# A change to a kernel

A Trainium2 kernel in raw Bass. Each change is traced through the code before it is run; then its result is given, and at the end why.

## The inputs

From the reference program:

~~~python
D_MODEL = 1024
BATCH = 1
SEQ = 256
DEPTH = 2
DEC_BATCH = 1
DEC_SEQ = 32
PAST_LEN = 256
CHUNK = 64
BLOCK = 16
GLA_HEADS = 4
GLA_DK = 48
GLA_DV = 96
GLA_GATE_RANK = 16
GLA_TAU = 16.0
HG_HEADS = 4
HG_DK = 64
HG_DV = 96
RG_WIDTH = 256
RG_BLOCKS = 4
RG_BLOCK_DIM = RG_WIDTH // RG_BLOCKS
RG_CONV = 4
RG_C = 8.0
MIX_WIDTH = GLA_HEADS * GLA_DV + HG_HEADS * HG_DV + RG_WIDTH
MEM_LEN = 256
XA_HEADS = 4
XA_DH = D_MODEL // XA_HEADS
D_FF = 2816
N_EXPERTS = 8
TOP_K = 2
N_DENSE = (DEPTH + 1) // 2
N_MOE = DEPTH // 2
EPS = 1e-6
IN_SIZES = (GLA_HEADS * GLA_DK, GLA_HEADS * GLA_DK, GLA_HEADS * GLA_DV, GLA_HEADS * GLA_DV, GLA_GATE_RANK,
            HG_HEADS * HG_DK, HG_HEADS * HG_DK, HG_HEADS * HG_DV, HG_HEADS * HG_DV,
            RG_WIDTH, RG_WIDTH)
IN_WIDTH = sum(IN_SIZES)
kernel_name = 'hymba_gla_hgrn2_rglru_stream_step'
~~~

The reference program's inputs, by name, type and shape:

~~~text
x_prompt: float32 [1, 256, 1024]
x_sample: float32 [1, 32, 1024]
state_gla: float32 [2, 1, 4, 48, 96]
state_hgrn: float32 [2, 1, 4, 64, 96]
state_rglru: float32 [2, 1, 256]
state_conv: float32 [2, 1, 3, 256]
cache_mem_k: float32 [2, 1, 256, 4, 256]
cache_mem_v: float32 [2, 1, 256, 4, 256]
mem_prompt: float32 [1, 256, 1024]
norm_mix: float32 [2, 1024]
norm_xattn: float32 [2, 1024]
norm_ffn: float32 [2, 1024]
norm_mem: float32 [2, 1024]
norm_final: float32 [1024]
w_in: float32 [2, 1024, 2960]
gla_wa2: float32 [2, 16, 192]
gla_ba: float32 [2, 192]
gla_onorm: float32 [2, 384]
hg_lb: float32 [2, 256]
hg_onorm: float32 [2, 384]
rg_conv_w: float32 [2, 4, 256]
rg_conv_b: float32 [2, 256]
rg_wr: float32 [2, 4, 64, 64]
rg_br: float32 [2, 256]
rg_wi: float32 [2, 4, 64, 64]
rg_bi: float32 [2, 256]
rg_lambda: float32 [2, 256]
w_out: float32 [2, 1024, 1024]
xa_wq: float32 [2, 1024, 1024]
xa_wk: float32 [2, 1024, 1024]
xa_wv: float32 [2, 1024, 1024]
xa_wo: float32 [2, 1024, 1024]
ffd_w1: float32 [1, 1024, 2816]
ffd_w3: float32 [1, 1024, 2816]
ffd_w2: float32 [1, 2816, 1024]
moe_router: float32 [1, 1024, 8]
moe_w1: float32 [1, 8, 1024, 2816]
moe_w3: float32 [1, 8, 1024, 2816]
moe_w2: float32 [1, 8, 2816, 1024]
~~~

## The kernel

This version passes the check below. Parts that the changes do not touch are left out, as marked.

~~~python
from contextlib import ExitStack
import numpy as np
import concourse.bass as bass
from concourse import mybir
F32 = mybir.dt.float32
F32R = mybir.dt.float32r
I32 = mybir.dt.int32
U32 = mybir.dt.uint32
ALU = mybir.AluOpType
ACT = mybir.ActivationFunctionType
AX = mybir.AxisListType
P = 128
D = 1024
KD = D // P
TP, TS = 256, 32
T = TP + TS
TILES = [(0, 128), (128, 128), (256, 32)]
LAYERS = 2
DK_G, DK_H, DV = 48, 64, 96
HEADS = 8
# ... lines 21 to 24 left out
MEM = 256
DFF = 2816
FT = DFF // P
STEPS = FT // 2
NE = 8
EPS = 1e-6
CH = 32
# ... lines 32 to 37 left out
SLOT = 2048
RING = 11
DSLOTS = 3
UNITS_E = 3 * STEPS
SPLITS = 3
WIDE = DFF // 512
# ... lines 44 to 53 left out
def dense_units():
    units = []
# ... lines 56 to 104 left out
def layer_program(nc, x_prompt, x_sample, state_gla, state_hgrn, state_rglru, state_conv, cache_mem_k, cache_mem_v,
# ... lines 106 to 110 left out
    units = dense_units()
    at = {}
    rows_y = nc.dram_tensor("moe_rows", [2 * T + C, D], F32, kind="Internal").ap()
    with ExitStack() as ctx:
# ... lines 115 to 117 left out
        def over(name, shape, offset, dt=F32R):
            return nc.alloc_sbuf_tensor_at(name, shape, dt, offset=offset)
        def sem(name):
            return ctx.enter_context(nc.semaphore(name))
        def view(base, off, *dims):
            n = int(np.prod(dims))
            flat = base[:, off:off + n]
            if len(dims) == 1:
                return flat
            names = " ".join("abcd"[i] for i in range(len(dims)))
            return flat.rearrange(f"p ({names}) -> p {names}", **{"abcd"[i]: dims[i] for i in range(1, len(dims))})
        ring = sb("ring", [P, RING * SLOT])
# ... lines 130 to 135 left out
        low = sb("low", [P, 9792])
# ... lines 137 to 156 left out
        ps = ctx.enter_context(nc.psum_tensor("ps", [P, 8, 512], F32))
        UP = DSLOTS * SLOT
# ... lines 159 to 175 left out
        pt = view(ring, UP + 11008, 8, T)
        prob = view(ring, UP + 13312, 3, 4, MEM)
        xtok = view(ring, UP, 3, D)
        mtok = view(ring, UP + 6912, 2, D)
        msq = view(ring, UP + 8960, D)
        stage = view(ring, UP + 6144, P)
        stage2 = view(ring, UP + 6272, P)
        prod = view(ring, UP + 12672, 2, T)
        v_tok = view(low, 0, 3, HEADS * DV)
        o_t = view(low, 2304, HEADS, T)
        a_comp = view(low, 2304, 2, 3, 4, CH)
        kd_tok = view(low, 2304 + 768, 3, 512)
        gate = view(low, 4608, HEADS, T)
        la = view(low, 6912, 2, T)
# ... lines 190 to 222 left out
        hg_hi = over("hg_hi", [P, KD, C], at["low"] + 4 * 3072)
        hg_lo = over("hg_lo", [P, KD, C], at["low"] + 4 * 3840)
        a_hi = over("a_hi", [P, 4, C], at["low"] + 4 * 8256)
        a_lo = over("a_lo", [P, 4, C], at["low"] + 4 * 8640)
        h_hi = over("h_hi", [P, KD, T], at["low"])
        xa_lo = over("xa_lo", [P, KD, T], at["hT"])
        ffn_lo = over("ffn_lo", [P, KD, T], at["ring"] + 4 * (UP + 13312))
        ox_hi = over("ox_hi", [P, KD, T], at["low"] + 4 * 2304)
        ox_lo = over("ox_lo", [P, KD, T], at["hT"])
        ff_hi = over("ff_hi", [P, FT, T], at["ring"] + 4 * UP)
        ff_lo = over("ff_lo", [P, FT, T], at["ring"] + 4 * (UP + FT * T))
        dw_hi = [over("dw_hi0", [P, SLOT], at["low"] + 4 * 4608), over("dw_hi1", [P, SLOT], at["low"] + 4 * 7488)]
        mg_hi = over("mg_hi", [P, KD, MEM], at["low"] + 4 * 7488)
# ... lines 236 to 241 stand in the diff
        y_hi = over("y_hi", [P, D], at["low"] + 4 * 3072)
        y_lo = over("y_lo", [P, D], at["low"] + 4 * 4096)
        acc01 = over("acc01", [P, 2, D], at["sq"], F32)
        acc2 = over("acc2", [P, D], at["xT"], F32)
        gain = over("gain", [P, D], at["xT"] + 4 * D, F32)
        xg = over("xg", [P, KD, T], at["kp"], F32)
        acc = [acc01[:, 0, :], acc01[:, 1, :], acc2[0:TS, :]]
        c_mix, c_xa, c_ff, c_mem, c_fin = 0, 16, 32, 48, 64
        c_lb, c_cb, c_br, c_bi, c_lam, c_cw, c_h0, c_c0 = 72, 76, 80, 84, 88, 92, 108, 112
        v_kA, v_kB, v_fb, v_sp, v_br, v_bi, v_ms = 0, 4, 8, 12, 16, 20, 24
        unit_in = [sem(f"unit_in{i}") for i in range(DSLOTS)]
# ... lines 253 to 299 left out
        qdec_ready = sem("qdec_ready")
# ... lines 301 to 307 left out
        mix_ready = sem("mix_ready")
# ... lines 309 to 336 left out
        rs_step = sem("rs_step")
        rs_ready = sem("rs_ready")
        out_ready = sem("out_ready")
        selT_ready = sem("selT_ready")
        ring_free = sem("ring_free")
# ... lines 342 to 347 stand in the diff
        h1_silu = sem("h1_silu")
        ff_hi_done = sem("ff_hi_done")
        ff_split = sem("ff_split")
        w2_half = sem("w2_half")
        kv_stored = sem("kv_stored")
# ... lines 353 to 372 left out
        for key, l, a, b in units:
            if key == "in":
                tag, m = {RX: ("rx", 2), RGT: ("rgt", 2), HF: ("hf", 2), HQ: ("hq", 2)}.get(a, (None, 0))
# ... lines 376 to 378 left out
                elif tag is None:
                    tag, m = ("v", 3) if GV <= a < GR or HI <= a < HGT else ("gate", 2)
                unit_last.append(last_of(tag, m))
            elif key in ("wk", "wv"):
                unit_last.append(last_of("kv", 2))
# ... lines 384 to 391 left out
            else:
                unit_last.append(CHUNK_NO["dn", a])
        landed, total = [], [0] * DSLOTS
        for n, (key, l, a, b) in enumerate(units):
            total[n % DSLOTS] += 32 if key == "out" else 16
# ... lines 397 to 403 stand in the diff
        NORMED = {0: 0, 3: KD, 5: 2 * KD, 6: 3 * KD}
        def unit_used(eng, n):
            key, l, a, b = units[n]
            if key == "w2" and b == 0:
                eng.wait_ge(w2_half, a + 1)
# ... lines 409 to 417 stand in the diff
        unit_of = {what: u for u, what in enumerate(of_unit)}
        up_done = {(kind, b): unit_of[kind, b, 1 if b < WIDE else 0] for kind in range(2) for b in range(BLOCKS)}
        def moe_slot(u):
            return (u + DSLOTS) % RING
        def as_kind(base, off, kind, b):
            if kind == 2:
# ... lines 424 to 426 left out
        def _(sp):
# ... lines 428 to 430 left out
            mats = {"in": w_in, "wk": xa_wk, "wv": xa_wv, "wq": xa_wq, "wo": xa_wo, "w1": ffd_w1, "w3": ffd_w3}
            qk_of = {("in", l, HF): l for l in range(LAYERS)}
            for n, (key, l, a, b) in enumerate(units):
                if n == 2:
                    sp.dma_start(mtok[:, :, :], mem_prompt[0].rearrange("(t p) d -> p t d", p=P)).then_inc(mem_in, 16)
                if (key, l, a) in qk_of:
# ... lines 437 to 440 left out
                    for i, off in enumerate((GQ, GK)):
# ... lines 442 to 445 left out
                if n >= DSLOTS:
                    unit_used(sp, n - DSLOTS)
                arrived = unit_in[n % DSLOTS]
                if key == "out":
                    sp.dma_start(slot(n, 10, P)[0:DV, 0:8, :],
                                 w_out[l][0:HEADS * DV, a:b].rearrange("(k p) n -> p k n", p=DV)).then_inc(arrived, 16)
                    sp.dma_start(slot(n, 10, P)[:, 8:10, :],
                                 w_out[l][HEADS * DV:, a:b].rearrange(by_feature, p=P)).then_inc(arrived, 16)
                elif key == "w2":
                    sp.dma_start(slot(n, STEPS, P),
                                 ffd_w2[0][STEPS * P * b:STEPS * P * (b + 1), P * a:P * a + P].rearrange(
                                     by_feature, p=P)).then_inc(arrived, 16)
                else:
                    sp.dma_start(slot(n, KD, b - a),
                                 mats[key][l][:, a:b].rearrange(by_feature, p=P)).then_inc(arrived, 16)
            def load(it, e, u, first=False):
                kind, s, half = of_unit[u]
                if u >= RING or not first:
                    sp.wait_ge(lo_done, it * UNITS_E + u - RING + 1)
                elif moe_slot(u) < DSLOTS:
# ... lines 466 to 468 left out
                dst = as_kind(ring, moe_slot(u) * SLOT, kind, s)
                if kind == 2:
                    src = moe_w2[0, bass.ds(e, 1), 256 * s:256 * s + 256, :].rearrange(
                        "e (k p) n -> p (e k) n", p=P)
                else:
                    w = moe_w3 if kind else moe_w1
                    rows_ = slice(512 * half, 512 * half + 512) if s < WIDE else slice(0, D)
                    src = w[0, bass.ds(e, 1), rows_, 512 * s:min(512 * s + 512, DFF)].rearrange(
# ... lines 477 to 497 left out
        def _(pool):
# ... lines 499 to 532 left out
            for l in range(LAYERS):
# ... lines 534 to 552 left out
                pool.wait_ge(act_emptied, emptied("kv", 16 * l + 7))
                pool.dma_start(mem_k_p[l, 0].rearrange("(t p) h d -> p t (h d)", p=P), kp[:, :, :]).then_inc(kv_stored, 16)
                def store_values():
                    pool.wait_ge(act_emptied, emptied("kv", 16 * l + 15))
# ... lines 557 to 604 left out
        def _(pe):
            state = {"c": 0, "u": 0, "m": 0}
            def mm(out, lhsT, rhs, first, last):
                return nc.tensor.matmul(out, lhsT, rhs, start=first, stop=last)
# ... lines 609 to 619 left out
            def next_unit(*dims):
                n = state["u"]
                state["u"] += 1
                pe.wait_ge(unit_in[n % DSLOTS], landed[n])
                return slot(n, *dims)
# ... lines 625 to 631 left out
            def next_split_unit(*dims):
                n, m = state["u"], state["m"]
                assert SPLIT_UNITS[m] == n
                state["u"] += 1
                state["m"] += 1
                pe.wait_ge(dw_split, m + 1)
                return view(hi_place(n, m), 0, *dims), view(dw_lo, (n % DSLOTS) * SLOT, *dims)
            def split_mm(out, xh, xl, wh, wl, first, last):
                mm(out, xh, wh, first, False)
                mm(out, xh, wl, False, False)
                return mm(out, xl, wh, False, last)
            def project_split(tag, w, m0, act_hi, act_lo, wait_tile=None):
                b = open_bank(tag)
                for k in range(KD):
                    if wait_tile is not None:
# ... lines 647 to 696 left out
            def kv_unit(j0, n):
                for j in range(j0, j0 + n):
                    if j % 2 == 0:
                        state["kvw"] = next_split_unit(KD, 256)
                    wh, wl = state["kvw"]
# ... lines 702 to 712 left out
            def turn_h(n):
                t_, g_ = TURNED[n]
                t0_, rows_ = TILES[t_]
# ... lines 716 to 721 left out
            for l in range(LAYERS):
# ... lines 723 to 792 left out
                for t, (t0, rows) in enumerate(TILES):
# ... lines 794 to 801 left out
                for c in range(NCH):
# ... lines 803 to 805 left out
                    for h in range(HEADS):
                        p0, pr = 64 * (h % 2), h // 2
                        last = mm(ps[p0:p0 + 64, 4 + c % 4, DV * pr:DV * pr + DV],
                                  kd_tok[r0:r0 + CH, tile, P * pr + p0:P * pr + p0 + 64],
                                  v_tok[r0:r0 + CH, tile, DV * h:DV * h + DV], True, True)
# ... lines 811 to 816 left out
                pe.wait_ge(qdec_ready, l + 1)
                for g in range(2):
# ... lines 819 to 821 left out
                    for h in range(4 * g, 4 * g + 4):
                        for t, (t0, rows) in enumerate(TILES):
                            mm(ps[0:DV, 4 + h % 4, t0:t0 + rows], v_tok[0:rows, t, DV * h:DV * h + DV],
                               a_full[0:rows, t, h // 2, h % 2, 0:rows], t == 0, False)
                    for c in range(NCH):
                        for h in range(4 * g, 4 * g + 4):
                            p0, pr = 64 * (h % 2), h // 2
                            s = s_all[p0:p0 + 64, c, pr, :] if c < 8 else s_init[p0:p0 + 64, pr, :]
                            last = mm(ps[0:DV, 4 + h % 4, CH * c:CH * c + CH], s, ql_t[p0:p0 + 64, pr, CH * c:CH * c + CH],
                                      False, c == NCH - 1)
                            if c == NCH - 1:
                                last.then_inc(o_ready, 1)
                for h in range(HEADS):
                    if h == 4:
                        kv_unit(13, 1)
                    pe.wait_ge(osq_ready, 8 * l + h + 1)
                    b = open_bank("oss")
# ... lines 839 to 852 stand in the diff
                        pe.wait_ge(cache_in, 32 * (l + 1))
                    for t in range(2):
                        for q4 in range(2):
                            b_ = open_bank("kt")
                            for j_ in range(4):
                                d_ = 4 * q4 + j_
# ... lines 859 to 861 left out
                for i in range(4):
                    w = next_split_unit(KD, 256)
                    for j in range(2):
                        project_split("wq", w, P * j, h_hi, xa_lo, norm_tile(3 * l + 1) if i == j == 0 else None)
# ... lines 866 to 870 left out
                def scores(t):
                    t0, rows = TILES[t]
                    keys = kts if t == 2 else ktp
                    for h in range(4):
# ... lines 875 to 879 left out
                        for j in range(2):
                            last = mm(ps[0:rows, bank, MEM * (h % 2):MEM * (h % 2) + MEM], qx[:, 2 * h + j, t0:t0 + rows],
# ... lines 882 to 900 left out
                for d in range(KD):
# ... lines 902 to 905 left out
                    for m in range(2):
                        mm(ps[:, b, 0:TP], vp[:, m, P * d:P * d + P], pt[:, 2 * h + m, 0:TP], m == 0, m == 1)
                    for m in range(2):
                        last = mm(ps[:, b, TP:T], vs[:, m, P * d:P * d + P], pt[:, 2 * h + m, TP:T], m == 0, m == 1)
# ... lines 910 to 923 left out
                if l == 0:
# ... lines 925 to 933 left out
                    for d in range(KD):
                        b = open_bank("dn")
                        for half in range(2):
                            wh, wl = next_split_unit(STEPS, P)
# ... lines 938 to 1000 left out
            def expert(it, last_one):
                def parts(kind, s, half=0):
# ... lines 1003 to 1006 left out
                def up(kind, b, half=0):
                    if kind == half == 0 and b:
                        pe.wait_ge(silu_ready, it * BLOCKS + b)
                    wh, wl = parts(kind, b, half)
# ... lines 1011 to 1024 left out
                def down(s):
# ... lines 1026 to 1028 left out
                    wh, wl = parts(2, s)
# ... lines 1030 to 1066 left out
                down(STEPS - 3)
                turn(WIDE)
                down(STEPS - 2)
                down(STEPS - 1)
# ... lines 1071 to 1074 left out
            for half in range(2):
                pe.wait_ge(y_hi_done, half + 1)
                for t, (t0, rows) in enumerate(TILES):
                    mm(ps[0:rows, (0, 4, 6)[t] + half, :], selT[0:C, t0:t0 + rows], y_hi[0:C, 512 * half:512 * half + 512],
                       True, False)
            for t, (t0, rows) in enumerate(TILES):
                for half in range(2):
                    pe.wait_ge(y_lo_done, half + 1)
                    last = mm(ps[0:rows, (0, 4, 6)[t] + half, :], selT[0:C, t0:t0 + rows],
# ... lines 1084 to 1086 left out
        def _(act):
# ... lines 1088 to 1099 left out
                return c % 4
            def f(out, in_, func, **kw):
                return nc.scalar.activation(out, in_, func, **kw)
            def unit_hi(count=1):
                for _ in range(count):
                    m = st["m"]
# ... lines 1106 to 1113 stand in the diff
                for d in range(KD):
                    unit_hi(before.get(d, 0))
                    wait_tile(d)
                    if i in SPLIT_NORM:
                        f(h_hi[:, d, :], xT[:, d, :], ACT.Copy, scale=par[:, gains + d:gains + d + 1]
                          ).then_inc(h_hi_done, 1)
                    f(sq[:, d, :], xT[:, d, :], ACT.Square).then_inc(squares_ready, 1)
                unit_hi(before.get(KD, 0))
                act.wait_ge(ssq_ready, i + 1)
                link(f(rstd[:, :], ps[:, 7, 0:T], ACT.Ln, scale=1.0 / D, bias=epsc[:, 0:1]))
                f(rstd[:, :], rstd[:, :], ACT.Exp, scale=-0.5).then_inc(rstd_ready, 1)
            def added(tag, n0):
                return lambda d: act.wait_ge(dve_emptied, emptied(tag, n0 + d))
# ... lines 1127 to 1144 left out
            act.dma_start(stage2[0:8, 0:DV], gla_onorm.rearrange("l (h v) -> (l h) v", v=DV)).then_inc(params_in, 16)
            act.dma_start(stage2[8:16, 0:DV], hg_onorm.rearrange("l (h v) -> (l h) v", v=DV)).then_inc(params_in, 16)
# ... lines 1147 to 1150 left out
            for l in range(LAYERS):
                norm(3 * l, added("dn", 0) if l else lambda d: act.wait_ge(resid_done, 1),
# ... lines 1153 to 1157 left out
                for j in range(2):
                    b = take("rx")
                    if l:
                        act.wait_ge(qdec_ready, l)
                    f(xc[:, j, 3:3 + TP], ps[:, b, 0:TP], ACT.Copy)
                    f(xc[:, j, 6 + TP:6 + TP + TS], ps[:, b, TP:T], ACT.Copy).then_inc(act_emptied, 1)
# ... lines 1164 to 1166 left out
                for j in range(2):
                    b = take("q")
                    f(q_t[:, j, :], ps[:, b, 0:T], ACT.Copy, scale=float(DK_G) ** -0.5).then_inc(act_emptied, 1)
                for j in range(2):
                    b = take("k")
                    f(k_t[:, j, :], ps[:, b, 0:T], ACT.Copy).then_inc(act_emptied, 1)
# ... lines 1173 to 1185 left out
                if l == 0:
                    for t in range(2):
                        for g in range(2):
                            b = take("mem")
                            f(memT[:, 4 * g:4 * g + 4, P * t:P * t + P],
                              ps[:, b, :].rearrange("p (j m) -> p j m", m=P), ACT.Copy).then_inc(act_emptied, 1)
# ... lines 1192 to 1198 left out
                f(gaT[0:RANK, :], ps[0:RANK, b, 0:T], ACT.Copy).then_inc(act_emptied, 1)
                def gate_copy(h):
                    b_ = take("gate")
                    f(gate[0:DV, h, :], ps[0:DV, b_, 0:T], ACT.Copy).then_inc(act_emptied, 1)
# ... lines 1203 to 1208 left out
                f(tn[:, :, :], la[:, :, :], ACT.Tanh, scale=-1.0).then_inc(tn_ready, 1)
                def value_copy(n):
                    for t, (t0, rows) in enumerate(TILES):
                        b_ = take("v")
                        f(v_tok[0:rows, t, 192 * n:192 * n + 192], ps[0:rows, b_, 0:192], ACT.Copy).then_inc(act_emptied, 1)
                def kv_copy(j0, n):
                    for j in range(j0, j0 + n):
                        b_ = take("kv")
                        dst = kp if j < 8 else vp
                        o = 256 * (j % 8 // 2)
                        f(dst[:, j % 2, o:o + 256], ps[:, b_, 0:256], ACT.Copy).then_inc(act_emptied, 1)
                        if j % 2 and j < 12:
                            unit_hi()
# ... lines 1222 to 1232 left out
                f(la[:, :, :], la[:, :, :], ACT.Exp).then_inc(beta_ready, 1)
# ... lines 1234 to 1252 left out
                f(mg_hi[:, :, :], memg[:, :, :], ACT.Copy).then_inc(mg_hi_done, 1)
                gate_copy(6)
                unit_hi()
# ... lines 1256 to 1258 left out
                unit_hi()
# ... lines 1260 to 1268 left out
                kv_copy(0, 5)
                for t, (t0, rows) in enumerate(TILES):
                    b = take("kdt")
                    f(kd_tok[0:rows, t, :], ps[0:rows, b, :], ACT.Copy).then_inc(act_emptied, 1)
                kv_copy(5, 5)
                act.wait_ge(lvl_taken, 6 * (l + 1))
                act.wait_ge(work_zeroed, l + 1)
                for blk in range(4):
                    r0 = CH * blk
                    nt = 3 if blk == 0 else 2
                    for pr in range(2):
                        for t in range(nt):
                            ins = f(a_full[r0:r0 + CH, t, :, pr, r0:r0 + CH], a_comp[r0:r0 + CH, pr, t, :, :], ACT.Copy)
                ins.then_inc(a_ready, 1)
# ... lines 1283 to 1297 stand in the diff
                    b = take("oss")
# ... lines 1299 to 1306 stand in the diff
                    act.wait_ge(mx_ready, 6 * l + 2 * t + g + 1)
                    for h in (2 * g, 2 * g + 1):
                        bank = (6 if t == 1 else 4) + h // 2
                        ins_ = f(prob[0:rows, t, h, :], ps[0:rows, bank, MEM * (h % 2):MEM * (h % 2) + MEM], ACT.Exp,
                                 scale=1.0 / 16, bias=att[0:rows, t, 4 + h:5 + h],
                                 accum_out=att[0:rows, t, 8 + h:9 + h])
                    ins_.then_inc(ex_ready, 1)
                def turn_copy(t):
                    t0, rows = TILES[t]
                    for g in range(2):
                        b_ = take("pt")
                        f(pt[:, 4 * g:4 * g + 4, t0:t0 + rows],
                          ps[:, b_, :].rearrange("p (j m) -> p j m", m=P)[:, :, 0:rows], ACT.Copy).then_inc(act_emptied, 1)
# ... lines 1320 to 1324 left out
                for d in range(KD):
                    c = CHUNK_NO["ox", 8 * l + d]
                    act.wait_ge(chunk_ready, c + 1)
                    f(ox_hi[:, d, :], ps[:, c % 4, 0:T], ACT.Copy).then_inc(h_hi_done, 1)
                if l == 0:
                    norm(2, added("wo", 0), {2: 1, 4: 1, 6: 1, 8: 1}, c_ff)
                if l == 0:
                    for step in range(STEPS):
# ... lines 1333 to 1335 left out
                        unit_hi(2)
                        for i in (2 * step, 2 * step + 1):
                            act.wait_ge(dve_emptied, emptied("h3", i))
                            f(ff_hi[:, i, :], prod[:, i % 2, :], ACT.Copy).then_inc(ff_hi_done, 1)
            def htok_copy(n):
# ... lines 1341 to 1345 left out
                f(htok[0:rows, t, 512 * g:512 * g + 512], ps[0:rows, b_, :], ACT.Copy).then_inc(act_emptied, 1)
            nc.scalar.preload_act_table_set("natural_log_exp_and_others")
            act.wait_ge(kv_stored, 16 * 2 * LAYERS)
            for d in range(KD):
                unit_hi(1 if d in (2, 4) else 0)
# ... lines 1351 to 1355 left out
                f(xg[:, d, :], xT[:, d, :], ACT.Copy, scale=par[:, gains:gains + 1]).then_inc(xg_ready, 1)
# ... lines 1357 to 1365 left out
            f(rs_tok[:, 0:2], ps[:, 4, 0:2], ACT.Copy).then_inc(rs_copied, 1)
            f(rs_tok[0:TS, 2:3], ps[0:TS, 4, 2:3], ACT.Copy).then_inc(rs_copied, 1)
            act.wait_ge(rs_copied, 2)
            act.wait_ge(act_emptied, emptied("htok", 5))
            for t, (t0, rows) in enumerate(TILES):
                f(htok[0:rows, t, :], htok[0:rows, t, :], ACT.Copy, scale=rs_tok[0:rows, t:t + 1]).then_inc(htok_ready, 1)
            def gather_hi(n):
                act.wait_ge(gathered, n)
                f(hg_hi[:, 0:5, :], ps[:, 5, 0:5 * C].rearrange("p (j m) -> p j m", m=C), ACT.Copy)
                f(hg_hi[:, 5:8, :], ps[:, 7, 0:3 * C].rearrange("p (j m) -> p j m", m=C), ACT.Copy).then_inc(hg_hi_done, 1)
            def weight_hi(it, u):
                act.wait_ge(moe_in[moe_slot(u)], it * (16 * UNITS_E // RING) + 16 * (u // RING + 1))
                act.wait_ge(w_used, it * UNITS_E + u + 1)
                f(view(w_hi, (u % SPLITS) * SLOT, SLOT), view(ring, moe_slot(u) * SLOT, SLOT),
                  ACT.Copy).then_inc(hi_done, 1)
            def expert(it, last_one):
# ... lines 1382 to 1387 left out
                def act_hi(b):
                    n = 4 if b < WIDE else 2
                    act.wait_ge(a_turned, it * BLOCKS + b + 1)
                    f(a_hi[:, 0:n, :], ps[:, 4, 0:n * C].rearrange("p (j m) -> p j m", m=C),
                      ACT.Copy).then_inc(a_hi_done, 1)
                for u in range(SPLITS, UNITS_E):
# ... lines 1394 to 1398 left out
                    if u == 5 and last_one:
                        act.wait_ge(sel_turned, 1)
                        f(selT[0:C, :], ps[0:C, 6, 0:T], ACT.Copy).then_inc(selT_ready, 1)
# ... lines 1402 to 1410 left out
            def x_copy(t):
                rows = TILES[t][1]
                for g in range(2):
# ... lines 1414 to 1416 left out
                    f(acc[t][:, 512 * g:512 * g + 512], ps[0:rows, b_, :], ACT.Copy).then_inc(act_emptied, 1)
# ... lines 1418 to 1433 left out
            for half in range(2):
                f(y_hi[0:C, 512 * half:512 * half + 512], ps[0:C, 2 + half, :], ACT.Copy).then_inc(y_hi_done, 1)
            for t, (t0, rows) in enumerate(TILES):
# ... lines 1437 to 1444 left out
        def _(dve):
# ... lines 1446 to 1457 left out
                st["c"] += 1
                return c % 4
            def unit_lo(count=1):
                for _ in range(count):
                    m = st["m"]
                    n = SPLIT_UNITS[m]
                    st["m"] += 1
                    dve.wait_ge(dw_hi_done, m + 1)
                    V.tensor_tensor(view(dw_lo, (n % DSLOTS) * SLOT, unit_words(n)), slot(n, unit_words(n)),
                                    view(hi_place(n, m), 0, unit_words(n)).bitcast(F32), ALU.subtract).then_inc(dw_split, 1)
            def add_residual(tag, before={}, split=None, scaled=False):
                def low_part(k):
                    i, gains, low_tile = split
                    dve.wait_ge(h_hi_done, H_BASE[i] + k + 1)
                    V.scalar_tensor_tensor(out=low_tile[:, k, :], in0=xT[:, k, :], scalar=par[:, gains + k:gains + k + 1],
                                           in1=h_hi[:, k, :].bitcast(F32), op0=ALU.mult, op1=ALU.subtract
                                           ).then_inc(h_split, 1)
                for d in range(KD):
                    unit_lo(before.get(d, 0))
                    b_ = take(tag)
                    if scaled:
                        link(V.tensor_tensor(prod[:, d % 2, :], ps[:, b_, 0:T], rstd[:, :], ALU.mult))
                        V.tensor_tensor(xT[:, d, :], xT[:, d, :], prod[:, d % 2, :], ALU.add).then_inc(dve_emptied, 1)
                    else:
                        V.tensor_tensor(xT[:, d, :], xT[:, d, :], ps[:, b_, 0:T], ALU.add).then_inc(dve_emptied, 1)
                    if split and d:
                        low_part(d - 1)
                if split:
                    low_part(KD - 1)
                unit_lo(before.get(KD, 0))
            def norm(i, gains):
                dve.wait_ge(rstd_ready, i + 1)
                for k in range(KD):
                    V.scalar_tensor_tensor(out=hT[:, k, :], in0=xT[:, k, :], scalar=par[:, gains + k:gains + k + 1],
                                           in1=rstd[:, :], op0=ALU.mult, op1=ALU.mult).then_inc(normed, 1)
# ... lines 1493 to 1495 left out
            for t, (t0, rows) in enumerate(TILES):
# ... lines 1497 to 1508 left out
            for l in range(LAYERS):
                norm(3 * l, c_mix + 8 * l)
                if l == 0:
# ... lines 1512 to 1514 left out
                    link(V.tensor_tensor(drv[:, 32:34], lb[:, 0:2], drv[:, 40:42], ALU.subtract))
                    link(V.tensor_tensor(drv[:, 34:36], lb[:, 2:4], drv[:, 40:42], ALU.subtract))
# ... lines 1517 to 1528 left out
                    for i, h in enumerate(LEVELS):
# ... lines 1530 to 1616 left out
                def level_e(i):
# ... lines 1618 to 1622 left out
                    V.tensor_tensor(ev[:, :, h:2 * h], bv[:, :, h:2 * h], mid, ALU.subtract).then_inc(e_ready, 1)
                def level_qk(i):
# ... lines 1625 to 1630 left out
                    ins_ = V.tensor_tensor(blocks(ql_t, 2 * h)[:, :, h:2 * h], blocks(q_t, 2 * h)[:, :, h:2 * h],
                                           ev[:, :, h:2 * h], ALU.mult)
                    ins_.then_inc(lvl_qk, 1)
                    dve.wait_ge(lvl_qk, 5 * l + i + 1)
                def level_take(idx):
                    dve.wait_ge(lvl_ready, 6 * l + idx + 1)
                    b0 = 4 if idx % 2 else 6
                    for pr in range(2):
# ... lines 1639 to 1641 left out
                        ins_ = V.copy_predicated(a_comp[0:CH, pr, 2, :, :],
                                                 masks[0:CH, idx:idx + 1, :].to_broadcast([CH, 4, CH]),
                                                 ps[0:CH, b0 + pr, 8 * CH:12 * CH].rearrange("p (g c) -> p g c", c=CH))
                    ins_.then_inc(lvl_taken, 1)
# ... lines 1646 to 1649 left out
                link(V.tensor_tensor(u_t[:, :, :], la[:, :, :], la[:, :, :], ALU.mult))
# ... lines 1651 to 1658 left out
                for j in range(2):
                    V.tensor_tensor_scan(out=tn[:, j, 0:TP], data0=la[:, j, 0:TP], data1=it_[:, j, 0:TP], initial=0.0,
                                         op0=ALU.mult, op1=ALU.add)
                    h0 = c_h0 + 2 * l + j
                    ins = V.tensor_tensor_scan(out=tn[:, j, TP:T], data0=la[:, j, TP:T], data1=it_[:, j, TP:T],
                                               initial=par[:, h0:h0 + 1], op0=ALU.mult, op1=ALU.add)
                link(ins)
                for g, t_ in enumerate((TP - 1, T - 1)):
                    V.tensor_copy(small[:, 4 * g + 2 * l:4 * g + 2 * l + 2], tn[:, :, t_])
                link(V.tensor_tensor(la[:, :, :], tn[:, :, :], gb[:, :, :], ALU.mult))
                level_take(1)
                for i in range(1, 5):
# ... lines 1671 to 1673 left out
                    else:
                        bv, ev = blocks(b_t, CH), blocks(e_t, CH)
                        V.tensor_tensor(ev[:, :, :], bv[:, :, CH - 1:CH].to_broadcast([P, PAIRS * NCH, CH]), bv[:, :, :],
                                        ALU.subtract).then_inc(e_ready, 1)
                        unit_lo(2)
                    if i == 3:
                        dve.wait_ge(mg_hi_done, l + 1)
                        V.tensor_tensor(mg_lo[:, :, :], memg[:, :, :], mg_hi[:, :, :].bitcast(F32),
                                        ALU.subtract).then_inc(mg_split, 1)
# ... lines 1683 to 1686 left out
                V.tensor_tensor(ql_t[:, :, :], q_t[:, :, :], e_t[:, :, :], ALU.mult).then_inc(qdec_ready, 1)
                unit_lo(2)
# ... lines 1689 to 1693 left out
                for c in range(NCH):
                    s_in = s_all[:, c, :, :] if c < 8 else s_init[:, :, :]
                    s_out = s_all[:, c + 1, :, :] if c < 7 else s_fin[:, c - 7, :, :]
                    link(V.tensor_tensor(s_out, s_in, eb[:, :, c, CH - 1:CH].to_broadcast([P, PAIRS, DV]), ALU.mult))
                    dve.wait_ge(kv_ready, 9 * l + c + 1)
                    V.tensor_tensor(s_out, s_out, ps[:, 4 + c % 4, 0:PAIRS * DV].rearrange("p (a v) -> p a v", v=DV),
                                    ALU.add).then_inc(kv_taken, 1)
                    dve.wait_ge(kv_taken, 9 * l + c + 1)
# ... lines 1702 to 1707 stand in the diff
                    col = 4 * l + h if h < 4 else 8 + 4 * l + h - 4
                    dve.wait_ge(o_taken, 8 * l + h + 1)
# ... lines 1710 to 1720 stand in the diff
                        for q4 in range(2):
                            b_ = take("kt")
                            V.tensor_copy((kts if g else ktp)[:, 4 * q4:4 * q4 + 4, P * t:P * t + P],
                                          ps[:, b_, :].rearrange("p (j m) -> p j m", m=P)).then_inc(dve_emptied, 1)
                for j in range(8):
# ... lines 1726 to 1729 left out
                    if j in (1, 3, 5):
                        unit_lo()
# ... lines 1732 to 1740 left out
                def divide(t, g):
# ... lines 1742 to 1744 left out
                    for h in (2 * g, 2 * g + 1):
                        ins_ = V.tensor_scalar(prob[0:rows, t, h, :], prob[0:rows, t, h, :],
                                               att[0:rows, t, 12 + h:13 + h], None, ALU.mult)
                    ins_.then_inc(pr_ready, 1)
# ... lines 1749 to 1760 left out
                unit_lo()
                for d in range(KD):
                    b = take("ox")
                    dve.wait_ge(h_hi_done, KD * (3 * l + 1) + d + 1)
                    V.tensor_tensor(ox_lo[:, d, :], ps[:, b, 0:T], ox_hi[:, d, :].bitcast(F32), ALU.subtract
                                    ).then_inc(dve_emptied, 1)
                if l:
                    add_residual("wo", {2: 1, 4: 1})
                else:
                    add_residual("wo", {2: 1, 4: 1, 6: 1, 8: 1}, (2, c_ff, ffn_lo))
                    dve.wait_ge(rstd_ready, 3)
                if l == 0:
                    for step in range(STEPS):
# ... lines 1774 to 1776 left out
                        unit_lo()
# ... lines 1778 to 1785 left out
                        for i in (2 * step, 2 * step + 1):
                            dve.wait_ge(ff_hi_done, i + 1)
                            V.tensor_tensor(ff_lo[:, i, :], prod[:, i % 2, :], ff_hi[:, i, :].bitcast(F32),
                                            ALU.subtract).then_inc(ff_split, 1)
# ... lines 1790 to 1841 left out
            def gather_lo(n):
# ... lines 1843 to 1845 left out
                V.tensor_tensor(hg_lo[:, 5:8, :], ps[:, 7, 0:3 * C].rearrange("p (j m) -> p j m", m=C),
                                hg_hi[:, 5:8, :].bitcast(F32), ALU.subtract).then_inc(hg_ready, 1)
# ... lines 1848 to 1850 left out
            def weight_lo(it, u):
                dve.wait_ge(hi_done, it * UNITS_E + u + 1)
                off = (u % SPLITS) * SLOT
                V.tensor_tensor(view(w_lo, off, SLOT), view(ring, moe_slot(u) * SLOT, SLOT),
                                view(w_hi, off, SLOT).bitcast(F32), ALU.subtract).then_inc(lo_done, 1)
            def expert(it, last_one):
# ... lines 1857 to 1863 left out
                def act_lo(b):
                    n = 4 if b < WIDE else 2
                    dve.wait_ge(a_hi_done, it * BLOCKS + b + 1)
                    V.tensor_tensor(a_lo[:, 0:n, :], ps[:, 4, 0:n * C].rearrange("p (j m) -> p j m", m=C),
                                    a_hi[:, 0:n, :].bitcast(F32), ALU.subtract).then_inc(a_split, 1)
# ... lines 1869 to 1926 left out
            for half in range(2):
                dve.wait_ge(y_hi_done, half + 1)
                V.tensor_tensor(y_lo[0:C, 512 * half:512 * half + 512], ps[0:C, 2 + half, :],
                                y_hi[0:C, 512 * half:512 * half + 512].bitcast(F32), ALU.subtract).then_inc(y_lo_done, 1)
# ... lines 1931 to 1964 left out
~~~

## The check

Each version is built for the chip and then run in the instruction-level simulator with its race detector on. The run must end, and the outputs must be finite and agree with the reference within bounds. A version can fail by a data race, a semaphore race, a deadlock, NaN or inf, wrong values, a read of memory that it has not written, or a refusal by the build. The simulator fills memory that was never written with NaN and refuses most reads of bytes that still belong to an earlier tile.

## Change 1, to the kernel above

~~~diff
--- before.py
+++ after.py
@@ -236,6 +236,11 @@
         mg_lo = over("mg_lo", [P, KD, MEM], at["ring"] + 4 * (UP + 13056))
         kvw_hi = [over("kvw_hi0", [P, SLOT], at["sq"]), over("kvw_hi1", [P, SLOT], at["hT"])]
         dw_lo = over("dw_lo", [P, DSLOTS * SLOT], at["ring"])
+        out_hi = [over("out_hi0", [P, 10 * P], at["ring"] + 4 * UP), over("out_hi1", [P, 10 * P], at["ring"] + 4 * (UP + 10 * P))]
+        la_hi = over("la_hi", [P, 2, T], at["ring"] + 4 * (UP + 20 * P))
+        la_lo = over("la_lo", [P, 2, T], at["low"] + 4 * 6912)
+        o_hi = over("o_hi", [P, HEADS, T], at["ring"] + 4 * (UP + 3456))
+        o_lo = over("o_lo", [P, HEADS, T], at["low"] + 4 * 2304)
         w_hi = over("w_hi", [P, SPLITS * SLOT], at["hT"])
         w_lo = over("w_lo", [P, SPLITS * SLOT], at["hT"] + 4 * SPLITS * SLOT)
         selT = over("selT", [P, T], at["low"] + 4 * 7256)
@@ -342,6 +347,10 @@
         dw_hi_done = sem("dw_hi_done")
         dw_split = sem("dw_split")
         h_hi_done = sem("h_hi_done")
+        la_hi_done = sem("la_hi_done")
+        la_split = sem("la_split")
+        o_hi_done = sem("o_hi_done")
+        o_split = sem("o_split")
         mg_hi_done = sem("mg_hi_done")
         mg_split = sem("mg_split")
         h_split = sem("h_split")
@@ -397,7 +406,11 @@
             landed.append(total[n % DSLOTS])
         DENSE_LAST = CHUNK_NO["wo", 8 * LAYERS - 1] + 1
         ATT_LAST = CHUNK_NO["ox", 8 * LAYERS - 1] + 1
-        SPLIT_UNITS = [n for n, unit in enumerate(units) if unit[0] != "in" and unit[0] != "out"]
+        SPLIT_UNITS = [n for n, unit in enumerate(units) if unit[0] != "in"]
+        KINDS = [{"wk": "kv", "wv": "kv", "out": "out"}.get(units[n][0], "dw") for n in SPLIT_UNITS]
+        NTH = [KINDS[:m].count(kind) for m, kind in enumerate(KINDS)]
+        PLACE_BEFORE = [next((p for p in range(m) if KINDS[p] == kind and NTH[p] == NTH[m] - 2), None)
+                        for m, kind in enumerate(KINDS)]
         H_BASE = {1: 0, 2: 2 * KD, 4: 3 * KD}
         SPLIT_NORM = {1: 0, 2: KD, 4: 2 * KD}
         POOLED = [1, 2, 3, 4, 5]
@@ -409,9 +422,9 @@
             else:
                 eng.wait_ge(chunk_ready, unit_last[n] + 1)
         def hi_place(n, m):
-            return (kvw_hi if units[n][0] in ("wk", "wv") else dw_hi)[m % 2]
+            return {"kv": kvw_hi, "out": out_hi, "dw": dw_hi}[KINDS[m]][NTH[m] % 2]
         def unit_words(n):
-            return STEPS * P if units[n][0] == "w2" else SLOT
+            return {"w2": STEPS * P, "out": 10 * P}.get(units[n][0], SLOT)
         def slot(n, *dims):
             return view(ring, (n % DSLOTS) * SLOT, *dims)
         of_unit = expert_units()
@@ -839,14 +852,18 @@
                     close_bank(mm(ps[0:DV, b, 0:T], ones[0:DV, 0:DV], osq[0:DV, h, :], True, True))
                 kv_unit(14, 2)
                 for d in range(KD):
-                    w = next_unit(10, P)
+                    wh, wl = next_split_unit(10, P)
                     b = open_bank("out")
+                    if d == 0:
+                        pe.wait_ge(la_split, l + 1)
+                    for j in range(2):
+                        split_mm(ps[:, b, 0:T], wh[:, 8 + j, :], wl[:, 8 + j, :], la_hi[:, j, :], la_lo[:, j, :],
+                                 j == 0, False)
                     for h in range(HEADS):
                         if d == 0:
-                            pe.wait_ge(mix_ready, HEADS * l + h + 1)
-                        mm(ps[:, b, 0:T], w[0:DV, h, :], o_t[0:DV, h, :], h == 0, False)
-                    for j in range(2):
-                        last = mm(ps[:, b, 0:T], w[:, 8 + j, :], la[:, j, :], False, j == 1)
+                            pe.wait_ge(o_split, HEADS * l + h + 1)
+                        last = split_mm(ps[:, b, 0:T], wh[0:DV, h, :], wl[0:DV, h, :], o_hi[0:DV, h, :], o_lo[0:DV, h, :],
+                                        False, h == HEADS - 1)
                     close_bank(last)
                 def turn_keys(g):
                     if g:
@@ -1106,8 +1123,8 @@
                     n = SPLIT_UNITS[m]
                     st["m"] += 1
                     act.wait_ge(unit_in[n % DSLOTS], landed[n])
-                    if m >= 2:
-                        unit_used(act, SPLIT_UNITS[m - 2])
+                    if PLACE_BEFORE[m] is not None:
+                        unit_used(act, SPLIT_UNITS[PLACE_BEFORE[m]])
                     f(view(hi_place(n, m), 0, unit_words(n)), slot(n, unit_words(n)), ACT.Copy).then_inc(dw_hi_done, 1)
             def norm(i, wait_tile, before={}, gains=None):
                 nc.scalar.preload_act_table_set("natural_log_exp_and_others")
@@ -1283,15 +1300,21 @@
                 f(gate[0:DV, :, :], gate[0:DV, :, :], ACT.Silu).then_inc(gate_silu, 1)
                 kv_copy(10, 2)
                 nc.scalar.preload_act_table_set("natural_log_exp_and_others")
+                act.wait_ge(qdec_ready, l + 1)
+                f(la_hi[:, :, :], la[:, :, :], ACT.Copy).then_inc(la_hi_done, 1)
                 for h in range(HEADS):
                     if h == 4:
                         kv_copy(12, 1)
+                        unit_hi()
                     act.wait_ge(o_ready, 8 * l + h + 1)
                     if h == 0:
                         act.wait_ge(a_ready, l + 1)
                         act.wait_ge(qdec_ready, l + 1)
                     f(osq[0:DV, h, :], ps[0:DV, 4 + h % 4, 0:T], ACT.Square).then_inc(osq_ready, 1)
                     f(o_t[0:DV, h, :], ps[0:DV, 4 + h % 4, 0:T], ACT.Copy).then_inc(o_taken, 1)
+                def head_hi(h):
+                    act.wait_ge(mix_ready, HEADS * l + h + 1)
+                    f(o_hi[0:DV, h, :], o_t[0:DV, h, :], ACT.Copy).then_inc(o_hi_done, 1)
                 for h in range(HEADS):
                     if h == 4:
                         kv_copy(13, 1)
@@ -1299,8 +1322,14 @@
                     f(osq[0:DV, h, :], ps[0:DV, b, 0:T], ACT.Ln, scale=1.0 / DV, bias=epsc[0:DV, 0:1]).then_inc(act_emptied, 1)
                     act.wait_ge(act_emptied, emptied("oss", 8 * l + h))
                     f(osq[0:DV, h, :], osq[0:DV, h, :], ACT.Exp, scale=-0.5).then_inc(ors_ready, 1)
-                kv_copy(14, 2)
-                norm(3 * l + 1, added("out", 8 * l), {6: 1, 8: 1}, c_xa + 8 * l)
+                    if h > 1:
+                        head_hi(h - 2)
+                head_hi(HEADS - 2)
+                head_hi(HEADS - 1)
+                kv_copy(14, 1)
+                unit_hi()
+                kv_copy(15, 1)
+                norm(3 * l + 1, added("out", 8 * l), {d: 1 for d in range(1, KD + 1)}, c_xa + 8 * l)
                 unit_hi(4)
                 def exps(t, g):
                     rows = TILES[t][1]
@@ -1702,6 +1731,8 @@
                     if c in (4, 6):
                         unit_lo()
                 unit_lo(2)
+                dve.wait_ge(la_hi_done, l + 1)
+                V.tensor_tensor(la_lo[:, :, :], la[:, :, :], la_hi[:, :, :].bitcast(F32), ALU.subtract).then_inc(la_split, 1)
                 dve.wait_ge(gate_silu, l + 1)
                 done = st["s"]
                 for h in range(HEADS):
@@ -1710,11 +1741,21 @@
                     V.scalar_tensor_tensor(out=o_t[0:DV, h, :], in0=o_t[0:DV, h, :], scalar=par2[0:DV, col:col + 1],
                                            in1=gate[0:DV, h, :], op0=ALU.mult, op1=ALU.mult).then_inc(dve_step, 1)
                     st["s"] += 1
+                def head_lo(h):
+                    dve.wait_ge(o_hi_done, HEADS * l + h + 1)
+                    V.tensor_tensor(o_lo[0:DV, h, :], o_t[0:DV, h, :], o_hi[0:DV, h, :].bitcast(F32), ALU.subtract
+                                    ).then_inc(o_split, 1)
+                unit_lo()
                 for h in range(HEADS):
                     dve.wait_ge(dve_step, done + h + 1)
                     dve.wait_ge(ors_ready, 8 * l + h + 1)
                     V.tensor_tensor(o_t[0:DV, h, :], o_t[0:DV, h, :], osq[0:DV, h, :], ALU.mult).then_inc(mix_ready, 1)
-                add_residual("out", {6: 1, 8: 1}, (3 * l + 1, c_xa + 8 * l, xa_lo))
+                    if h > 2:
+                        head_lo(h - 3)
+                for h in range(HEADS - 3, HEADS):
+                    head_lo(h)
+                unit_lo()
+                add_residual("out", {d: 1 for d in range(1, KD + 1)}, (3 * l + 1, c_xa + 8 * l, xa_lo))
                 dve.wait_ge(rstd_ready, 3 * l + 2)
                 def key_copies(g):
                     for t in range(2):
~~~

### Trace

1. Hunks in order.
- H1: adds tensors `out_hi[0..1]` (ring, UP+0 and UP+1280, 1280 words each), `la_hi` (ring, UP+2560, 576 words), `la_lo` (low+6912), `o_hi` (ring, UP+3456, 2304 words), `o_lo` (low+2304). All are F32R.
- H2: four semaphores, `la_hi_done`, `la_split`, `o_hi_done`, `o_split`.
- H3: "out" units join `SPLIT_UNITS`; adds `KINDS`, `NTH`, `PLACE_BEFORE`.
- H4: `hi_place` picks by kind and `NTH[m] % 2`; `unit_words` is `10 * P` = 1280 for "out".
- H5: PE's out projection uses `next_split_unit(10, P)` and `split_mm`; waits on `la_split` and `o_split` replace `mix_ready`.
- H6: ACT's `unit_hi` waits on the unit at `PLACE_BEFORE[m]`.
- H7, H8: ACT copies `la_hi` and `o_hi`, gains two `unit_hi()` calls, and a `before` of d = 1..8.
- H9, H10: DVE writes `la_lo` and `o_lo`, gains two `unit_lo()` calls and the same `before`.

2. What does the DMA write for an "out" unit? SP issues two transfers:
- `slot(n, 10, P)[0:DV, 0:8, :]`, which is partitions 0..95, words 0..1023.
- `slot(n, 10, P)[:, 8:10, :]`, which is partitions 0..127, words 1024..1279.

Partitions 96..127 of words 0..1023 are not written by the unit. The old PE code read `w[0:DV, h, :]` and `w[:, 8 + j, :]`, exactly the written area.

3. What reads the slot now? `unit_hi` runs `f(view(hi_place(n, m), 0, unit_words(n)), slot(n, unit_words(n)), ACT.Copy)`. `view` slices `base[:, off:off + n]`, so this reads `ring` on all 128 partitions, words 0..1279 of the slot. `unit_lo` reads the same area. Partitions 96..127 by words 0..1023 are read although this unit never loaded them.

4. Who wrote those bytes last, and under which name? `dw_lo = over("dw_lo", [P, DSLOTS * SLOT], at["ring"])` is a separate tensor over slots 0..2. `unit_lo` writes `view(dw_lo, (n % DSLOTS) * SLOT, unit_words(n))` on all partitions, in place over the slot. The previous tenant of the first "out" unit's slot is unit n−3. The body of `dense_units` is left out, but PE's order is printed: `kv_unit(13, 1)`, `kv_unit(14, 2)`, then the out loop, each turn of which takes the next unit. `kv_unit` takes one split unit per two j, so j = 0..15 gives eight wk/wv units right before the eight "out" units. Unit n−3 is the kv unit for j = 10, 11. Its `unit_lo` wrote 2048 words on 128 partitions under the name `dw_lo`. The out DMA rewrites under `ring` only the area of step 2. ACT's first added `unit_hi()`, at h == 4 after `kv_copy(12, 1)`, then reads through `ring` 32 partitions by 1024 words that still belong to `dw_lo`.

5. Does the order of calls put an out unit there? ACT's printed kv calls before `kv_copy`: one after `gate_copy(6)`, one more, then j = 1, 3, 5, 7, 9, 11 inside `kv_copy`, eight in all. So the added call is the ninth, out unit 0. The other units load with `slot(n, KD, b - a)` or `slot(n, STEPS, P)` on all 128 partitions; 8·256 = 2048 and 11·128 = 1408 equal their `unit_words`, so each earlier split read was fully covered by a fresh `ring` write. The out unit is the first with a hole. The simulator refuses most reads of bytes that still belong to an earlier tile, and this read occurs on every schedule at l = 0. The values themselves are finite and PE uses only `wh[0:DV, h, :]`, so the numbers would be unaffected.

6. Do the hi and lo counts match? New out units per layer: 8. ACT: two added calls plus `before` growing from 2 to 8 entries (d = 1..7 in the loop, d = 8 after) gives +8. DVE: two `unit_lo()` plus 6 gives +8. In `norm`, d = 1..6 split out units 2..7, and d = 7, 8 split the first two wq units. The counts agree.

7. Does a cycle stop the run before step 4's read? Out unit 0's DMA needs `unit_used(sp, n - DSLOTS)`, the chunk j = 11, which PE closes before the o_ready stage; `kv_copy(10, 2)` precedes. `PLACE_BEFORE` is None for NTH 0 and 1. ACT therefore reaches the read. Later: out unit 1 needs the slot of kv unit j = 12, 13, done at `kv_unit(13, 1)`, and ACT calls it after `kv_copy(14, 1)`. Out unit 2 at d = 1 needs chunk out 0, which needs `o_split` 8, given by `head_lo(7)` after `head_hi(7)`, earlier on ACT. DVE's first added `unit_lo()` follows waits on `o_taken` for all heads, which lie behind ACT's h == 4 call. No cycle appears.

8. Are the split activations ordered? `la` is written by `link(V.tensor_tensor(la...))` before `qdec_ready` is incremented on DVE, and ACT waits `qdec_ready, l + 1` before copying to `la_hi`. DVE overwrites those bytes as `la_lo` after `la_hi_done, l + 1`. For heads: `mix_ready` h+1, then `head_hi(h)`, `o_hi_done` h+1, `head_lo(h)`, `o_split` h+1, PE. ACT's `head_hi(h - 2)` at h = 2 needs `mix_ready` 1, which needs `ors_ready` 1, already issued; DVE's `head_lo(0)` at h = 3 needs `head_hi(0)`, issued after `ors_ready` 3. At l = 1 the values are offset by 8. These chains hold. PE's removed `mix_ready` wait is implied by `o_split`.

9. Do the new ring tensors collide? `out_hi` UP+0..2559, `la_hi` 2560..3135, `o_hi` 3456..5759 are disjoint. The other views at these offsets (lines 159 to 175) are left out, so their liveness cannot be checked. No new allocation is made, since all are placed over existing space.

10. PSUM flags: in each chunk the first `split_mm` has `first` true at j = 0 only, writes `ps[:, b, 0:T]` on 128 partitions, and 29 further matmuls accumulate. Operands are F32R on both sides, N = 288 ≤ 512, and they start at partition 0. This is legal in form.

11. Weighing. Counts, waits and accumulation close on printed lines. A race on the unseen views under `out_hi`, `la_hi` or `o_hi` is only possible. The full-partition read of the out slot is certain and is met at the first out unit of layer 0. The forecast is a refused read of bytes still held by `dw_lo` in partitions 96..127.

Verdict before the run: it reads memory that it has not written, or goes out of bounds (chance of passing: 30 in 100).

### Result

The version read memory that it had not written, or went out of bounds.

~~~text
RuntimeError: Attempt to read data for sbuf tensor ring (id: 6) accessed memory that's potentially conflicting with
  - dw_lo_66 (line 119, 
~~~

## Trying a fix

Steps 3 to 5 found this. The cut message names `ring` and `dw_lo_66`: the full-height copy of an out unit meets partitions 96..127, words 0..1023, left under `dw_lo`. `unit_lo` repeats the slip. Both splits must cover only the two areas that the DMAs load.

~~~diff
--- before.py
+++ after.py
@@ -426,4 +426,8 @@
         def unit_words(n):
             return {"w2": STEPS * P, "out": 10 * P}.get(units[n][0], SLOT)
+        def unit_parts(n):
+            if units[n][0] == "out":
+                return [(DV, 0, HEADS * P), (P, HEADS * P, 10 * P)]
+            return [(P, 0, unit_words(n))]
         def slot(n, *dims):
             return view(ring, (n % DSLOTS) * SLOT, *dims)
@@ -1126,5 +1130,8 @@
                     if PLACE_BEFORE[m] is not None:
                         unit_used(act, SPLIT_UNITS[PLACE_BEFORE[m]])
-                    f(view(hi_place(n, m), 0, unit_words(n)), slot(n, unit_words(n)), ACT.Copy).then_inc(dw_hi_done, 1)
+                    for rows_, w0, w1 in unit_parts(n):
+                        part = f(view(hi_place(n, m), 0, unit_words(n))[0:rows_, w0:w1],
+                                 slot(n, unit_words(n))[0:rows_, w0:w1], ACT.Copy)
+                    part.then_inc(dw_hi_done, 1)
             def norm(i, wait_tile, before={}, gains=None):
                 nc.scalar.preload_act_table_set("natural_log_exp_and_others")
@@ -1493,6 +1500,10 @@
                     st["m"] += 1
                     dve.wait_ge(dw_hi_done, m + 1)
-                    V.tensor_tensor(view(dw_lo, (n % DSLOTS) * SLOT, unit_words(n)), slot(n, unit_words(n)),
-                                    view(hi_place(n, m), 0, unit_words(n)).bitcast(F32), ALU.subtract).then_inc(dw_split, 1)
+                    for rows_, w0, w1 in unit_parts(n):
+                        part = V.tensor_tensor(view(dw_lo, (n % DSLOTS) * SLOT, unit_words(n))[0:rows_, w0:w1],
+                                               slot(n, unit_words(n))[0:rows_, w0:w1],
+                                               view(hi_place(n, m), 0, unit_words(n))[0:rows_, w0:w1].bitcast(F32),
+                                               ALU.subtract)
+                    part.then_inc(dw_split, 1)
             def add_residual(tag, before={}, split=None, scaled=False):
                 def low_part(k):
~~~

Both copies now read exactly the loaded areas, and the out matmuls read exactly those areas of the high and low parts. One increment per unit remains, on the second instruction of the same engine, as in `gather_hi`, so the counts stand. No space is added. The main risk is a fault the early stop hid: the left-out views under `out_hi`, `la_hi` and `o_hi` may still be in use. That keeps the chance moderate. Chance of passing: 77 in 100.

The patched version passed the check.

The run confirms that both splits may stay inside the loaded areas and that one increment per unit suffices; the hunks for ACT and DVE were not run one without the other, and the patched version was not run on a chip. The patch cures the fault, adds no wait and keeps the whole change, at one more instruction per out unit on ACT and on DVE. The forecast speaks of "left-out views"; `ff_hi` and `xtok` are printed and overlap the new tensors too.

## Why change 1 failed

The deciding rule is the simulator's: most reads through one name are refused where the bytes still belong to another tensor, even if no later result uses them. The message names no instruction; ACT's copy for the first out unit is likely the reader, since `unit_lo` waits on `dw_hi_done`. Before the change, `unit_hi` read only units whose DMA covers all 128 partitions, and out units were read only by PE, inside the loaded area.

By the code only the checker objects: the stale rows flow elementwise into rows 96..127 of the hi and lo tiles, which `wh[0:DV, h, :]` and `wl[0:DV, h, :]` never read (not run on a chip).

The trace in hindsight. Steps 2 to 4 decided it. One statement is false, and it did not decide the result: step 9 says that the other views at these offsets are left out, but `xtok` (UP+0..3071) and `ff_hi` (UP+0..6335) are printed and overlap the new tensors. Steps 4 and 5 took the unit order from PE's and ACT's printed calls, with `dense_units` left out; the message confirms the pair of tensors but not which unit or layer. Step 9 left the liveness of the overlapping views unchecked. The patched version keeps `out_hi`, `la_hi` and `o_hi` at the same offsets and the same waits, so the simulator found no race there and no cycle of the kind that steps 7 and 8 looked for.

To carry over. When a whole-slot copy or subtract is extended to a new kind of unit, compare its partitions and words with what that unit's DMAs write, and find under which aliased tensor name any uncovered bytes were last written.
